# A change to a kernel

A Trainium2 kernel in Tile. Each change is traced through the code before it is run; then its result is given, and at the end why.

## The inputs

From the reference program:

~~~python
D_MODEL = 1024
BATCH = 1
SEQ = 1024
DEPTH = 1
MEM_LEN = 256
EPS = 1e-6
GLA_HEADS = 4
GLA_DK = 64
GLA_DV = 128
GLA_RANK = 16
GLA_TAU = 16.0
GLA_CHUNK = 64
SWA_HEADS = 8
SWA_KV_HEADS = 2
SWA_DH = 64
WINDOW = 128
REL_BUCKETS = 32
REL_MAX_DIST = 128
CROSS_HEADS = 4
CROSS_DH = D_MODEL // CROSS_HEADS
D_FF = 2816
CONV_WIDTH = 3
GLA_KW = GLA_HEADS * GLA_DK
GLA_VW = GLA_HEADS * GLA_DV
SWA_QW = SWA_HEADS * SWA_DH
SWA_KVW = SWA_KV_HEADS * SWA_DH
D_MIX = GLA_VW + SWA_QW
IN_SPLITS = (GLA_KW, GLA_KW, GLA_VW, GLA_VW, GLA_RANK, SWA_QW, SWA_KVW, SWA_KVW)
D_IN = 2320
kernel_name = "hybrid_gla_swa_parallel_heads"
_drawn_inputs = setup_inputs
def setup_inputs(seed: int = 0) -> dict:
    key = jax.random.key(seed)
    ks = jax.random.split(key, 24)
    f32 = jnp.float32
    def nrm(k, shape, scale):
        return jax.random.normal(k, shape, f32) * scale
    def gain(k, shape):
        return 1.0 + 0.02 * jax.random.normal(k, shape, f32)
    return {
        "x": nrm(ks[0], (BATCH, SEQ, D_MODEL), 1.0),
        "mem": nrm(ks[1], (BATCH, MEM_LEN, D_MODEL), 1.0),
        "norm_mix": gain(ks[2], (DEPTH, D_MODEL)),
        "w_in": nrm(ks[3], (DEPTH, D_MODEL, D_IN), D_MODEL ** -0.5),
        "w_alpha": nrm(ks[4], (DEPTH, GLA_RANK, GLA_KW), GLA_RANK ** -0.5),
        "b_alpha": nrm(ks[5], (DEPTH, GLA_KW), 0.1),
        "gla_gain": gain(ks[6], (DEPTH, GLA_DV)),
        "rel_bias": nrm(ks[7], (REL_BUCKETS, SWA_HEADS), 0.5),
        "sinks": nrm(ks[8], (DEPTH, SWA_HEADS), 0.5),
        "w_out": nrm(ks[9], (DEPTH, D_MIX, D_MODEL), D_MIX ** -0.5),
        "norm_cross": gain(ks[10], (DEPTH, D_MODEL)),
        "norm_mem": gain(ks[11], (DEPTH, D_MODEL)),
        "w_q_c": nrm(ks[12], (DEPTH, D_MODEL, D_MODEL), D_MODEL ** -0.5),
        "w_k_c": nrm(ks[13], (DEPTH, D_MODEL, D_MODEL), D_MODEL ** -0.5),
        "w_v_c": nrm(ks[14], (DEPTH, D_MODEL, D_MODEL), D_MODEL ** -0.5),
        "w_o_c": nrm(ks[15], (DEPTH, D_MODEL, D_MODEL), D_MODEL ** -0.5),
        "norm_ffn": gain(ks[16], (DEPTH, D_MODEL)),
        "w_up": nrm(ks[17], (DEPTH, D_MODEL, 2 * D_FF), D_MODEL ** -0.5),
        "conv_w": nrm(ks[18], (DEPTH, CONV_WIDTH, 2 * D_FF), CONV_WIDTH ** -0.5),
        "conv_b": nrm(ks[19], (DEPTH, 2 * D_FF), 0.01),
        "w_down": nrm(ks[20], (DEPTH, D_FF, D_MODEL), D_FF ** -0.5),
        "norm_final": gain(ks[21], (D_MODEL,)),
    }
def setup_inputs(seed=0):
    import zlib
    import numpy as np
    out = dict(_drawn_inputs(seed))
    spreads = {}
    factors = {'norm_mix': 3.032,
     'b_alpha': 2.792,
     'gla_gain': 6.208,
     'sinks': 28.939,
     'norm_cross': 8.0,
     'norm_mem': 8.0,
     'norm_ffn': 12.017,
     'conv_b': 24.029,
     'norm_final': 7.523}
    for name, (base, spread) in spreads.items():
        noise = np.random.default_rng([zlib.crc32(name.encode()), seed]).standard_normal(out[name].shape)
        drawn = base * np.exp(spread * noise) if base else spread * noise
        out[name] = __import__('jax').numpy.asarray(drawn.astype(out[name].dtype))
    for name, factor in factors.items():
        out[name] = (out[name] * factor).astype(out[name].dtype)
    return out
~~~

## The kernel

This version passes the check below. Parts that the changes do not touch are left out, as marked.

~~~python
import math
from contextlib import ExitStack, contextmanager
import numpy as np
import concourse.bass as bass
import concourse.tile as tile
from concourse import mybir
from concourse.masks import make_identity
F32 = mybir.dt.float32
F32R = mybir.dt.float32r
BF16 = mybir.dt.bfloat16
I32 = mybir.dt.int32
AF = mybir.ActivationFunctionType
# ... lines 13 to 15 left out
P = 128
T = 1024
D = 1024
NT = T // P
NK = D // P
MEM = 256
DFF = 2816
NJ = DFF // P
EPS = 1e-6
BUCKETS = 32
NREL = 383
# ... lines 27 to 33 stand in the diff
    m = np.zeros((BUCKETS + 1, NREL), np.float32)
    for i in range(NREL):
        n = 255 - i
        if not 0 <= n < 128:
            m[BUCKETS, i] = 1.0
# ... lines 39 to 44 left out
class Layer:
    def __init__(self, ctx, tc, a, out):
        self.tc, self.nc, self.a, self.out = tc, tc.nc, a, out
        e = ctx.enter_context
        self.const = e(tc.tile_pool(name="const", bufs=1))
# ... lines 50 to 56 left out
    def pool(self, name, side="left"):
        with self.tc.tile_pool(name=name, bufs=1, side=side, reuse_waits="tile") as p:
            yield lambda tag, shape=(P, T), dt=F32, bufs=1: p.tile(list(shape), dt, name=self.name(tag), tag=tag,
                                                                  bufs=bufs)
    def wslot(self, s, shape=(P, NK, P)):
        return self.wnew("w", shape, F32R, NW)
    def stage(self, shape=(P, NK, P)):
        return self.wnew("st", shape, F32, 3)
    def small(self, s, shape, dt=F32, bufs=3):
        return self.tiny.tile(list(shape), dt, name=self.name(s), tag=s, bufs=bufs)
    def bc_tile(self, s):
        return self.const.tile([P, T], F32, name=self.name(s), tag="bc", bufs=1)
    @contextmanager
    def banks(self, **roles):
        with self.tc.tile_pool(name=self.name("psum"), bufs=1, space=PSUM, reuse_waits="tile") as self.psum:
            self.roles = roles
            yield
    def bank(self, role):
        return self.psum.tile([P, 512], F32, name=self.name("ps" + role), tag=role, bufs=self.roles[role])
    def split(self, src, hi, lo, gain=None):
        nc = self.nc
        if gain is None:
            h = nc.scalar.copy(out=hi, in_=src)
            l = nc.vector.tensor_tensor(out=lo, in0=src, in1=hi.bitcast(F32), op=ALU.subtract)
        else:
            h = nc.scalar.mul(out=hi, in_=src, mul=gain)
# ... lines 83 to 101 stand in the diff
        mm(out, lhsT=lh, rhs=rl, start=False, stop=False)
        mm(out, lhsT=ll, rhs=rh, start=False, stop=stop)
    def proj_t(self, w, act, evac, order=range(NK), role="F"):
        hi, lo = w
        order = list(order)
        for h in range(2):
            ps = self.bank(role)
            for k in order:
                xh, xl = act(k, h)
                self.mm3(ps, hi[:, k], lo[:, k], xh, xl, k == order[0], k == order[-1])
            evac(slice(512 * h, 512 * h + 512), ps)
    @staticmethod
    def whole(tiles):
        return lambda k, h: tuple(t[:, 512 * h:512 * h + 512] for t in tiles[k])
    def rsqrt(self, dst, ssq, n, width):
        nc = self.nc
        for f in self.rsqrt_steps(dst, ssq, n, width):
            f()
    def rsqrt_steps(self, dst, ssq, n, width):
# ... lines 121 to 124 left out
        def guess():
            nc.vector.tensor_scalar(out=v, in0=ssq, scalar1=1.0 / n, scalar2=EPS, op0=ALU.mult, op1=ALU.add)
            nc.scalar.activation(out=t, in_=v, func=AF.Ln)
            nc.scalar.activation(out=y, in_=t, func=AF.Exp, scale=-0.5)
        def newton():
            nc.vector.tensor_tensor(out=t, in0=y, in1=y, op=ALU.mult)
            nc.vector.tensor_tensor(out=t, in0=t, in1=v, op=ALU.mult)
            nc.vector.tensor_scalar(out=t, in0=t, scalar1=-0.5, scalar2=1.5, op0=ALU.mult, op1=ALU.add)
            nc.vector.tensor_tensor(out=dst, in0=y, in1=t, op=ALU.mult)
        return guess, newton
    def sumsq(self, src, acc, n):
        junk = self.const.tile([P, T], BF16, name=self.name("junk"), tag="junk", bufs=1)
        self.nc.scalar.activation(out=junk[:, :n], in_=src, func=AF.Square, accum_out=acc)
    def broadcast_rows(self, cols, bc, halves=(0, 1), role="O"):
        nc = self.nc
        for h in halves:
            ps = self.bank(role)
            for i in range(4):
                nc.tensor.matmul(ps[:, i * P:(i + 1) * P], rhs=self.ident, start=True, stop=True,
                                 lhsT=cols[:, 4 * h + i:4 * h + i + 1].to_broadcast([P, P]))
            nc.scalar.copy(out=bc[:, 512 * h:512 * h + 512], in_=ps)
    def rstd_of_sum(self, sq):
        nc = self.nc
        ps = self.bank("O")
        for i in range(NT):
            nc.tensor.matmul(ps[:, i:i + 1], lhsT=sq[:, i * P:(i + 1) * P], rhs=self.ones[:, 0:1],
                             start=True, stop=True)
        r = self.small("rstd", [P, NT])
        self.rsqrt(r, ps[:, :NT], D, NT)
        return r
    def act_set(self, s, after):
        with self.tc.issue_after(after.ins):
            self.nc.scalar.preload_act_table_set(s)
    def constants(self):
        nc, a, const = self.nc, self.a, self.const
        nc.scalar.preload_act_table_set(EXP_LN)
        self.ident = const.tile([P, P], F32, name="ident")
        make_identity(nc, self.ident)
        self.ones = const.tile([P, P], F32, name="ones")
        nc.vector.memset(self.ones, 1.0)
        rows = [("norm_mix", a["norm_mix"], 8), ("norm_mem", a["norm_mem"], 8), ("norm_cross", a["norm_cross"], 8),
                ("norm_ffn", a["norm_ffn"], 8), ("gla_gain", a["gla_gain"], 1), ("conv_b", a["conv_b"], 44),
                ("cw0", a["conv_w"][:, 0], 44), ("cw1", a["conv_w"][:, 1], 44), ("cw2", a["conv_w"][:, 2], 44)]
        self.vec = const.tile([P, 2 * P], F32, name="vec")
# ... lines 169 to 180 stand in the diff
        nc.tensor.transpose(ps[:, :at], v[:at, :], self.ident[:at, :at])
        nc.vector.tensor_copy(out=self.vec[:, base:base + at], in_=ps[:, :at])
        self.vec_at += at
    def masks(self, keep):
        nc, const = self.nc, self.const
        self.mask_cum = keep("mask_cum", [P, P], F32)
        self.mask_rev = keep("mask_rev", [P, P], F32)
        self.mask_att = keep("mask_att", [P, P], I32)
        for m in (self.mask_cum, self.mask_rev):
            nc.gpsimd.memset(m, 1.0 / 16)
            nc.gpsimd.memset(m[0:64, 64:128], 0.0)
            nc.gpsimd.memset(m[64:128, 0:64], 0.0)
        nc.gpsimd.affine_select(out=self.mask_cum, in_=self.mask_cum, pattern=[[1, P]], compare_op=ALU.is_ge,
                                fill=0.0, base=0, channel_multiplier=-1)
# ... lines 195 to 200 stand in the diff
    def swa_bias(self, new):
        nc, a = self.nc, self.a
        oh = new("oh", [BUCKETS + 1, NREL])
        nc.sync.dma_start(out=oh, in_=a["onehot"])
        rel = self.small("rel", [BUCKETS + 1, 8], bufs=1)
        nc.vector.memset(rel[BUCKETS:BUCKETS + 1], NEG)
        nc.sync.dma_start(out=rel[:BUCKETS], in_=a["rel_bias"])
        ps = self.bank("O")
# ... lines 209 to 211 left out
        line = self.dram.tile([8, NREL], F32, name="line")
        nc.gpsimd.dma_start(out=line, in_=sb)
        skew = self.dram.tile([8, P * NREL], F32, name="skew")
        for g in range(2):
            hs = slice(4 * g, 4 * g + 4)
            nc.sync.dma_start(out=skew[hs].rearrange("h (q i) -> h q i", i=NREL),
                              in_=line[hs].unsqueeze(1).to_broadcast([4, P, NREL]))
        src = skew[:, 127:127 + P * (NREL - 1)].rearrange("h (q i) -> q h i", i=NREL - 1)
        self.bias = [new("bias", [P, 4, 256], bufs=2) for _ in range(2)]
        for g in range(2):
            nc.sync.dma_start(out=self.bias[g], in_=src[:, 4 * g:4 * g + 4, 0:256])
        srow = self.small("srow", [1, 8], bufs=1)
        nc.sync.dma_start(out=srow, in_=a["sinks"])
        ps = self.bank("O")
# ... lines 226 to 232 left out
        nc.vector.tensor_scalar(out=self.nsink, in0=self.sink, scalar1=-1.0, scalar2=None, op0=ALU.mult)
    def memory(self, new):
        nc, a = self.nc, self.a
        rows = []
        for i in range(2):
            t = self.stage((P, T))
            nc.sync.dma_start(out=t, in_=a["mem"][0, i * P:(i + 1) * P, :])
            rows.append(t)
        ssq = self.small("mssq", [P, 2], bufs=1)
        r = self.small("mrs", [P, 2], bufs=1)
        for i in range(2):
            self.sumsq(rows[i], ssq[:, i:i + 1], T)
# ... lines 245 to 252 stand in the diff
                for i in range(2):
                    nc.tensor.transpose(ps[:, (2 * q + i) * P:(2 * q + i + 1) * P],
                                        rows[i][:, (k + q) * P:(k + q + 1) * P], self.ident)
            for q in range(2):
                self.split(ps[:, q * MEM:(q + 1) * MEM], mh[k + q], ml[k + q], self.v("norm_mem", k + q))
        self.k_d = self.dram.tile([4, P, T], F32, name="k_d")
        self.v_d = self.dram.tile([4, P, T], F32, name="v_d")
        def save(src, d, part):
            t = new("la", [P, 2, MEM], F32R, 4)
            self.split(src, t[:, 0], t[:, 1])
            dst = d.rearrange("p (s x m) -> p s x m", s=2, x=2)[:, :, part]
            nc.gpsimd.dma_start(out=dst, in_=t.bitcast(F32))
        yield
        wv = a["w_v_c"][0].rearrange("(kt p) c -> p kt c", p=P)
        for c in range(0, 4, 2):
# ... lines 268 to 276 stand in the diff
                    for i in range(2):
                        for q in range(2):
                            save(ps[i][:, q * MEM:(q + 1) * MEM], self.v_d[c + q], i)
                yield
        for h in range(4):
            for d in range(2):
                ps = self.bank("O")[:, :MEM]
                wh, wl = self.load_cols(a["w_k_c"][0], (2 * h + d) * P)
                for k in range(NK):
                    self.mm3(ps, wh[:, k], wl[:, k], mh[k], ml[k], k == 0, k == NK - 1)
                save(ps, self.k_d[h], d)
                yield
    def load_x(self, keep, new, rows):
        for i in rows:
# ... lines 291 to 332 stand in the diff
        w = self.a["w_in"][0].rearrange("(kt p) c -> p kt c", p=P)
        hs, ls = [], []
        for g in range(ks.start, ks.stop, step):
            m = min(step, ks.stop - g)
            pieces, at = [], 0
# ... lines 338 to 350 stand in the diff
        evac(i, ps)
    def rows_a(self, keep, new):
        nc = self.nc
        self.ga = keep("ga", [P, NT, 16])
        self.sv = new("sv", [P, NT, P])
        self.gva = keep("gva", [P, NT, P])
        def evac(i, ps):
            r = self.rstd[:, i:i + 1]
            nc.scalar.mul(out=self.ga[:, i], in_=ps[:, 0:16], mul=r)
# ... lines 360 to 375 stand in the diff
            self.nc.vector.tensor_scalar(out=self.gvb[i // 2][:, i % 2], in0=ps[:, :384],
                                         scalar1=self.rstd[:, i:i + 1], scalar2=None, op0=ALU.mult)
        n, hs, ls = self.row_weights([(640, 384)], range(4, NK), lambda s, sh: new("wg", sh, F32R, 8))
        for i in range(NT):
            self.row_tile(i, (n, first[1] + hs, first[2] + ls), evac)
    def gla_v(self, i, h):
        return self.gva[:, i] if h == 0 else self.gvb[i // 2][:, i % 2, P * (h - 1):P * h]
    def gate_silu(self, after):
        with self.tc.issue_after(after.ins):
            for t in self.gr:
                last = self.nc.scalar.activation(out=t, in_=t, func=AF.Silu)
        self.act_set(EXP_LN, last)
    def cols_in(self, t, w, scale):
        for _ in self.cols_parts(t, w, scale):
            pass
        return t
    def cols_parts(self, t, w, scale):
        hi, lo = w
        for h in range(2):
            sl = slice(512 * h, 512 * h + 512)
            ps = self.bank("F")
            for k in range(NK):
                xh, xl = self.xact(k, h)
                self.mm3(ps, hi[:, k], lo[:, k], xh, xl, k == 0, k == NK - 1)
            self.nc.vector.scalar_tensor_tensor(out=t[:, sl], in0=ps, scalar=scale, in1=self.rstd_bc[:, sl],
                                                op0=ALU.mult, op1=ALU.mult)
            yield
    def cols_gla(self, keep):
        w = self.a["w_in"][0]
        self.gk, self.gq, self.gr = [], [], []
        for tiles, tag, c0, n, scale in ((self.gr, "gr", 1024, 4, 1.0), (self.gk, "gk", 256, 2, 1.0),
                                         (self.gq, "gq", 0, 2, 0.125)):
# ... lines 408 to 423 stand in the diff
        nc.scalar.dma_start(out=wal[:16], in_=a["w_alpha"][0])
        nc.scalar.dma_start(out=wal[16:17], in_=a["b_alpha"])
        at = new("att", [17, T])
        nc.vector.memset(at, 1.0)
        for h in range(2):
            ps = self.bank("S")
            for i in range(4):
                nc.tensor.transpose(ps[:16, i * P:(i + 1) * P], self.ga[:, 4 * h + i], self.ident)
            nc.vector.tensor_copy(out=at[:16, 512 * h:512 * h + 512], in_=ps[:16])
        self.la = []
        for g in range(NT // 2):
            ps = self.bank("S")
            for i in range(2):
                nc.tensor.matmul(ps[:, 256 * i:256 * i + 256], lhsT=at[:, (2 * g + i) * P:(2 * g + i + 1) * P],
# ... lines 438 to 441 left out
            nc.scalar.activation(out=e, in_=e, func=AF.Exp, scale=-1.0)
# ... lines 443 to 445 left out
            self.la.append(la)
    def gla_decays(self, new):
        nc = self.nc
        self.ke = []
        for g in range(NT // 2):
            pg = self.bank("S")
# ... lines 452 to 457 left out
            pk = self.bank("S")
            for i in range(2):
                for t in range(2):
                    c = 256 * i + P * t
                    nc.tensor.transpose(pk[:, c:c + P], self.gk[t][:, (2 * g + i) * P:(2 * g + i + 1) * P], self.ident)
            nc.vector.tensor_tensor(out=kf, in0=pk, in1=kf, op=ALU.mult)
            self.ke.append(ke)
        self.dec = new("dec", [P, 2, 16])
        for h in range(2):
            sl = slice(512 * h, 512 * h + 512)
            for t in range(2):
                ps = self.bank("S")
# ... lines 470 to 472 left out
                                     rhs=self.mask_cum, start=True, stop=True)
                eb, en = new("eb", [P, 512], bufs=2), new("eb", [P, 512], bufs=2)
                nc.scalar.activation(out=eb, in_=ps, func=AF.Exp)
                nc.scalar.activation(out=en, in_=ps, func=AF.Exp, scale=-1.0)
                nc.vector.tensor_copy(out=self.dec[:, t, 8 * h:8 * h + 8],
# ... lines 478 to 484 stand in the diff
        self.att2 = new("att", [P, 2, 4, P])
# ... lines 486 to 498 stand in the diff
                    self.gla_output(i - 2, o, new)
                for _ in range(late):
                    next(memory)
                po = self.gla_products(i, states)
                if i + 2 < NT:
                    states = self.gla_states(i + 2, states[4], new)
                    self.gla_attention(i + 2)
                o = self.gla_norm(po, new)
            for _ in memory:
                pass
            self.gla_output(NT - 2, o, new)
        for u in range(2):
            for h in range(2):
                hi, lo = self.og[u][h]
                for t in range(2):
                    self.mix[2 * u + t, h] = (hi[:, t], lo[:, t])
    def gla_states(self, i, state, new):
        nc = self.nc
        ps = [self.bank("S").rearrange("p (q t v) -> p q t v", q=2, t=2) for _ in range(2)]
# ... lines 518 to 525 left out
        for n in range(4):
            nxt = new("S", [P, 2, P], bufs=5)
            for t in range(2):
                nc.vector.scalar_tensor_tensor(out=nxt[:, t], in0=state[:, t],
                                               scalar=self.dec[:, t, 2 * i + n:2 * i + n + 1],
                                               in1=ps[n % 2][:, n // 2, t], op0=ALU.mult, op1=ALU.add)
            state = nxt
            states.append(nxt)
        return states
    def gla_attention(self, i):
        nc = self.nc
        pa = [self.bank("S").rearrange("p (n i) -> p n i", n=4) for _ in range(2)]
        for q in range(2):
            tk = slice((i + q) * P, (i + q + 1) * P)
            for h in range(4):
                t, p = h // 2, h % 2
                pr = slice(64 * p, 64 * p + 64)
                nc.tensor.matmul(pa[p][:, 2 * q + t], lhsT=self.gk[t][pr, tk], rhs=self.gq[t][pr, tk],
                                 start=True, stop=True)
        mask = self.mask_att.unsqueeze(1).to_broadcast([P, 4, P])
        for p in range(2):
            nc.vector.copy_predicated(out=self.att2[:, p], mask=mask, data=pa[p])
    def gla_products(self, i, states):
        mm = self.nc.tensor.matmul
        po = [self.bank("F").rearrange("p (n v) -> p n v", n=4) for _ in range(2)]
        for q in range(2):
            for t in range(2):
                for p in range(2):
                    first = q == t == 0
                    mm(po[p][:, 2 * q + t], lhsT=self.att2[:, p, 2 * q + t], rhs=self.gla_v(i + q, 2 * t + p),
                       start=first, stop=False, skip_group_check=not first)
        for q in range(2):
            for t in range(2):
                for c, p in ((0, 0), (1, 1), (0, 1), (1, 0)):
                    pr = slice(64 * p, 64 * p + 64)
                    c0 = (i + q) * P + 64 * c
                    mm(po[p][64 * c:64 * c + 64, 2 * q + t], lhsT=self.gq[t][pr, c0:c0 + 64],
                       rhs=states[2 * q + c][pr, t], start=False, stop=True, skip_group_check=q + t > 0)
        return po
    def gla_norm(self, po, new):
        nc = self.nc
        ssq = self.small("gssq", [P, 8])
        for p in range(2):
            sq = new("lse", [P, 512], bufs=2).rearrange("p (n v) -> p n v", n=4)
            nc.scalar.activation(out=sq, in_=po[p], func=AF.Square)
            nc.vector.tensor_reduce(out=ssq[:, 4 * p:4 * p + 4], in_=sq, axis=mybir.AxisListType.X, op=ALU.add)
        r = self.small("grs", [P, 8])
        self.rsqrt(r, ssq, P, 8)
        o = [new("o", [P, 4, P], bufs=2) for _ in range(2)]
# ... lines 575 to 578 left out
    def gla_output(self, i, o, new):
        nc = self.nc
        tk = slice(i * P, (i + 2) * P)
        sl = slice((i % 4) * P, (i % 4 + 2) * P)
        for u in range(2):
# ... lines 584 to 591 left out
            hi, lo = self.og[u][i // 4]
            self.split(gated, hi[:, :, sl], lo[:, :, sl])
    def swa(self, new, fill):
        nc = self.nc
        self.ow_d = self.dram.tile([2, 2, 2, P, T], F32, name="ow_d")
        with self.tc.manual_schedule(engines={mybir.EngineType.PE}):
            probs, last = self.swa_softmax(0, new)
            for b in range(NT):
# ... lines 600 to 603 left out
                pts = self.swa_transposed(b, done, new)
# ... lines 605 to 616 left out
        ps = [[self.bank("S").rearrange("p (t k) -> p t k", t=2) for _ in range(2)] for _ in range(2)]
# ... lines 618 to 651 left out
    def swa_transposed(self, b, probs, new):
        nc = self.nc
        out = []
        for j in range(self.swa_keys(b)[1] // P):
            for g in range(2):
# ... lines 657 to 660 left out
                pts = new("pts", [P, 512], bufs=9)
# ... lines 662 to 664 left out
    def swa_values(self, b, pts, new):
# ... lines 666 to 675 left out
        for s, t in enumerate(ow):
            for u in range(2):
                dst = self.ow_d[s, u, b // 4].rearrange("p (t q) -> p t q", t=2)[:, :, (b % 4) * P:(b % 4 + 1) * P]
                src = t[:, 256 * u:256 * u + 256].bitcast(F32).rearrange("p (t q) -> p t q", t=2)
                nc.gpsimd.dma_start(out=dst, in_=src)
    def swa_mix(self):
        for h in range(2):
            for u in range(2):
                hi, lo = (self.xnew("x", [P, 2, 512], F32R, 16) for _ in range(2))
# ... lines 685 to 688 left out
    def mix_out(self, new, hcnew):
# ... lines 690 to 694 left out
        for j in range(NK):
            c = slice(j * P, (j + 1) * P)
            pieces = [(lambda t: t[:, 0:4], w[0:512, c].rearrange("(kt p) c -> p kt c", p=P))]
# ... lines 698 to 702 left out
            def evac(sl, ps, j=j):
                res = new("res", [P, 512], bufs=3)
                nc.sync.dma_start(out=res, in_=self.xt_d[j, :, sl])
                hi, lo = self.hc[j // 2][sl.start // 512]
# ... lines 707 to 719 left out
    def add_residual(self, ps, res, ss, first, hi, lo, gain, new):
# ... lines 721 to 726 left out
        else:
            sq = new("sq", [P, 512], bufs=2)
            nc.scalar.activation(out=sq, in_=res, func=AF.Square)
            nc.vector.tensor_tensor(out=ss, in0=ss, in1=sq, op=ALU.add)
    def cross(self, new, cpnew, o8):
# ... lines 732 to 738 left out
        for h in range(4):
# ... lines 740 to 744 left out
            for d in range(2):
                def evac(sl, ps, d=d):
# ... lines 747 to 749 left out
            for n in range(2):
                pth, ptl = new("pt", [P, 2, 512], F32R, 4), new("pt", [P, 2, 512], F32R, 4)
                for g in range(2 * n, 2 * n + 2):
                    ps = self.bank("S").rearrange("p (i k) -> p i k", i=2)
                    for i in range(2):
                        tk = slice((2 * g + i) * P, (2 * g + i + 1) * P)
# ... lines 756 to 763 left out
                    for i in range(2):
                        nc.scalar.activation(out=pr[:, i], in_=ps[:, i], func=AF.Exp, bias=mx[:, i:i + 1],
                                             scale=rs[:, 2 * g + i:2 * g + i + 1], accum_out=den[:, i:i + 1])
# ... lines 767 to 774 left out
                    sl = slice(256 * (g % 2), 256 * (g % 2) + 256)
# ... lines 776 to 783 left out
    def cross_out(self, new, sqnew, o8, hcnew):
        nc, a = self.nc, self.a
        sp = []
        for t, (tag, bufs) in zip(self.oc, [("q", 8)] * 4 + [("kv", 4)] * 2 + [("pt", 4)] * 2):
            hi, lo = new(tag, dt=F32R, bufs=bufs), new(tag, dt=F32R, bufs=bufs)
# ... lines 789 to 814 left out
    def ffn_norm(self, anew):
        self.ab = {}
        for h, kh in ((1, 0), (1, 1), (0, 0), (0, 1)):
            sl = slice(512 * h, 512 * h + 512)
# ... lines 819 to 841 left out
    def ffn_split_sums(self, hcnew, which):
        for n, half in which:
            parts = [self.act_part(hcnew, half) for _ in range(2)]
            dst = [(t[0][:, q], t[1][:, q]) for t in parts for q in range(2)]
# ... lines 846 to 850 left out
    def up_plain(self, w, new):
        act = self.paired(self.u)
        us = [new("uy", bufs=4) for _ in range(2)]
        for h in range(2):
            for (wh, wl), u, role in zip(w, us, "FS"):
# ... lines 856 to 858 left out
                sl = slice(512 * h, 512 * h + 512)
                self.nc.vector.tensor_tensor(out=u[:, sl], in0=ps, in1=self.bc[:, sl], op=ALU.mult)
        return us
    def up_weights(self, j, wnew):
        nc = self.nc
        tt = nc.vector.tensor_tensor
        src = self.a["w_up"][0].rearrange("(kt p) c -> p kt c", p=P)
# ... lines 866 to 868 left out
        def parts(t, slot):
            hi, lo = slot(), slot()
# ... lines 871 to 882 left out
    def up_winograd(self, j, weights, new, xnew):
# ... lines 884 to 894 left out
        p1, p6, p5 = (self.bank("FS"[j % 2]) for _ in range(3))
        t0, t1s = slice(0, 512), slice(512, 1024)
        product(p1, b11, self.ab[0, 0], True)
        nc.scalar.copy(out=v1, in_=p1)
# ... lines 899 to 901 left out
        nc.scalar.copy(out=ug[:, t0], in_=p1)
# ... lines 903 to 927 left out
    def down_loads(self, pre, hcnew):
        nc, n = self.nc, NJ // 2
        slots = iter([lambda: pre("pre", [P, 2, 512], F32, 6)] * 6 + [lambda: hcnew("act0", [P, 2, 512], F32, 8)] * 8 +
                     [lambda: hcnew("act1", [P, 2, 512], F32, 8)] * 8 +
                     [lambda: self.dnew("res", [P, 2, 512], F32, 17)] * 17)
        a = {(h, kh): [None] * n for h in range(2) for kh in range(2)}
        b = {(kh, c): [None] * n for kh in range(2) for c in range(2)}
        def fetch(x, key, k, tile, count):
            x[key][k:k + count] = [tile[:, q] for q in range(count)]
            if x is a:
                src = self.g_d[n * key[1] + k:n * key[1] + k + count, :, 512 * key[0]:512 * key[0] + 512]
                src = src.rearrange("k p t -> p k t")
            else:
                src = self.a["w_down"][0, (n * key[0] + k) * P:(n * key[0] + k + count) * P,
# ... lines 942 to 956 left out
    def ffn_down(self, pre, hcnew):
        nc, n = self.nc, NJ // 2
        tt = nc.vector.tensor_tensor
        sub, add, mult = ALU.subtract, ALU.add, ALU.mult
# ... lines 961 to 972 left out
        def product(ps, left, right, first, before=(), later=(), ops=(), tail=1):
            def step(i, k, g, w):
                tk = slice(i * P, (i + 1) * P)
# ... lines 976 to 1014 left out
        def row_factors(t, count):
            ssq, r = self.small("fssq", [P, 4])[:, :count], self.small("frs", [P, 4])[:, :count]
            guess, newton = self.rsqrt_steps(r, ssq, D, count)
            def first():
                tt(out=ssq, in0=acc[:, t:t + count, 0], in1=acc[:, t:t + count, 1], op=add)
                guess()
            return r, [first, newton]
        def finish(t, r, done, dc, todo, tc):
            def f():
                nc.scalar.mul(out=done, in_=done, mul=r)
                nc.sync.dma_start(out=self.out[0, t * P:(t + 1) * P, 512 * dc:512 * dc + 512], in_=done)
                sl = slice(512 * tc, 512 * tc + 512)
                nc.vector.scalar_tensor_tensor(out=todo, in0=todo, scalar=r, in1=nfin[:, sl], op0=mult, op1=mult)
                nc.scalar.dma_start(out=self.out[0, t * P:(t + 1) * P, sl], in_=todo)
            return f
        def take(gen, count):
            for _ in range(count):
                next(gen, None)
# ... lines 1033 to 1040 left out
        yield
        nc.sync.dma_start(out=nfin, in_=self.a["norm_final"].rearrange("(o d) -> o d", o=1).to_broadcast([P, D]))
# ... lines 1043 to 1049 left out
        x = [self.bank(r) for r in "TOFS"]
        c11 = [self.dnew("c11", [P, 512], F32, 4) for _ in range(4)]
        c12 = [self.dnew("c12", [P, 512], F32, 4) for _ in range(4)]
# ... lines 1053 to 1055 left out
        y = [self.bank(r) for r in "FSFS"]
# ... lines 1057 to 1063 left out
        def s1(k):
            comb(a21[k], a21[k], a22[k], add)
            comb(a11[k], a21[k], a11[k], sub)
            return a21[k]
        def c11_done(i, ps):
            nc.scalar.copy(out=c12[i], in_=ps)
            half_row(c12[i], c11[i], i, 0)()
        done = [lambda i=i, ps=y[i]: nc.scalar.copy(out=c12[i], in_=ps) for i in range(4)]
        late = [half_row(c12[i], c11[i], i, 0) for i in range(4)]
        y = [self.bank(r) for r in "FSFS"]
# ... lines 1074 to 1078 left out
        product(x, lambda k: a11[k], t2, False, later=late+[gain(c11[i], 0) for i in range(4)])
# ... lines 1080 to 1082 left out
        before = [snapshot(x[i], c22[i], 4 + i, 1) for i in range(4)]
# ... lines 1084 to 1099 left out
            r, steps = row_factors(i, 1)
            for f in steps:
                f()
            finish(i, r, c11[i], 0, c12[i], 1)()
    def run(self):
# ... lines 1105 to 1130 stand in the diff
            o8 = o8s.enter_context(self.pool("o8"))
# ... lines 1132 to 1138 stand in the diff
                with self.pool("sq") as sqnew:
                    self.cross_out(new, sqnew, o8, hcnew)
            pres = ExitStack()
            with self.pool("a", "right") as anew, self.pool("u", "right") as new, \
                    self.pool("wx", "right") as wnew:
                with o8s:
                    self.bc = self.bc_tile("rbf")
                    self.broadcast_rows(self.rf, self.bc, role="T")
                    us = self.up_plain(self.plain_weights(0), new)
                    self.ffn_norm(anew)
                    for j in range(1, NPLAIN):
                        weights = self.plain_weights(j)
# ... lines 1151 to 1153 left out
                        us = self.up_plain(weights, new)
                    self.ffn_split_sums(hcnew, ((2, 0), (1, 0)))
                    weights = self.up_weights(NPLAIN, wnew)
                    self.ffn_split_sums(hcnew, ((3, 1), (4, 1)))
                    silu = self.ffn_up(NPLAIN - 1, us, new)
                pre = pres.enter_context(self.pool("pre"))
                with self.pool("xy") as xnew:
                    for j in range(NPLAIN, NJ):
                        if j > NPLAIN:
                            weights = self.up_weights(j, wnew)
                        us = self.up_winograd(j, weights, new, xnew)
                        if j == NJ - 1:
                            down = self.ffn_down(pre, hcnew)
                            next(down)
                        silu = self.ffn_up(j, us, new)
            self.act_set(EXP_LN, silu)
            with wstack, hcs, pres, self.pool("res") as self.dnew:
                list(down)
_INS = ["x", "mem", "norm_mix", "w_in", "w_alpha", "b_alpha", "gla_gain", "rel_bias", "sinks", "w_out",
        "norm_cross", "norm_mem", "w_q_c", "w_k_c", "w_v_c", "w_o_c", "norm_ffn", "w_up", "conv_w", "conv_b",
        "w_down", "norm_final"]
def build(shapes):
# ... lines 1176 to 1178 left out
    out = nc.dram_tensor("out_0_dram", (1, T, D), F32, kind="ExternalOutput").ap()
    with tile.TileContext(nc) as tc, ExitStack() as ctx:
        Layer(ctx, tc, a, out).run()
    return nc
def kernel(**inputs):
    from concourse.bass_utils import run_bass_kernel_spmd
    arrays = {n: np.ascontiguousarray(inputs[n]) for n in _INS}
    arrays["onehot"] = rel_onehot()
    nc = build({n: v.shape for n, v in arrays.items()})
    r = run_bass_kernel_spmd(nc, [{f"in_{n}_dram": v for n, v in arrays.items()}], core_ids=[0])
    return r.results[0]["out_0_dram"]
~~~

## The check

Each version is built for the chip and then run in the instruction-level simulator with its race detector on. The run must end, and the outputs must be finite and agree with the reference within bounds. A version can fail by a data race, a semaphore race, a deadlock, NaN or inf, wrong values, a read of memory that it has not written, or a refusal by the build. The simulator fills memory that was never written with NaN and refuses most reads of bytes that still belong to an earlier tile. Tile gives a tile its slot at its first write; tiles of one tag take their slots in the order in which the code first writes them, while other ready work may be reordered; a deadlock over slots is found when the kernel is built.

## Change 1, to the kernel above

~~~diff
--- before.py
+++ after.py
@@ -27,7 +27,6 @@
 NW = 6
 NPLAIN = 3
 AHEAD = 2
-GROUPS = (1, 1, 2, 2, 2)
 EXP_LN = "natural_log_exp_and_others"
 NEG = -1e30
 def rel_onehot():
@@ -83,19 +82,22 @@
             l = nc.vector.scalar_tensor_tensor(out=lo, in0=src, scalar=gain, in1=hi.bitcast(F32),
                                                op0=ALU.mult, op1=ALU.subtract)
         return h, l
-    def load(self, pieces, shape=(P, NK, P), alloc=None, parts=1):
+    def load(self, pieces, shape=(P, NK, P), alloc=None, parts=1, gains=None):
         st = self.stage(shape)
         for dst, src in pieces:
             self.nc.sync.dma_start(out=dst(st), in_=src)
+        if gains is not None:
+            self.nc.vector.tensor_tensor(out=st, in0=st, in1=gains.unsqueeze(2).to_broadcast(list(shape)),
+                                         op=ALU.mult)
         alloc = alloc or self.wslot
         hi, lo = alloc("wh", shape), alloc("wl", shape)
         n = shape[1] // parts
         for c in range(0, shape[1], n):
             self.split(st[:, c:c + n], hi[:, c:c + n], lo[:, c:c + n])
         return hi, lo
-    def load_cols(self, w, c0):
+    def load_cols(self, w, c0, gains=None):
         src = w.rearrange("(kt p) c -> p kt c", p=P)[:, :, c0:c0 + P]
-        return self.load([(lambda t: t, src)])
+        return self.load([(lambda t: t, src)], gains=gains)
     def mm3(self, out, lh, ll, rh, rl, start, stop):
         mm = self.nc.tensor.matmul
         mm(out, lhsT=lh, rhs=rh, start=start, stop=False)
@@ -169,12 +171,12 @@
         self.col = {}
         self.vec_rows = rows
         self.vec_at = 0
-    def vectors(self, group, new):
+    def vectors(self, group, new, queue):
         nc, base = self.nc, self.vec_at
         v = new("vrows", [P, P], bufs=2)
         at = 0
         for nm, src, n in group:
-            nc.gpsimd.dma_start(out=v[at:at + n, :], in_=src.rearrange("o (n p) -> (o n) p", p=P))
+            queue.dma_start(out=v[at:at + n, :], in_=src.rearrange("o (n p) -> (o n) p", p=P))
             self.col[nm] = base + at
             at += n
         ps = self.bank("O")
@@ -195,6 +197,9 @@
         nc.gpsimd.affine_select(out=self.mask_rev, in_=self.mask_rev, pattern=[[-1, P]], compare_op=ALU.is_gt,
                                 fill=0.0, base=0, channel_multiplier=1)
         nc.vector.tensor_scalar(out=self.mask_att, in0=self.mask_cum, scalar1=16.0, scalar2=None, op0=ALU.mult)
+    def mix_gains(self, k, n):
+        c = self.col["norm_mix"] + k
+        return self.vec[:, c:c + n]
     def v(self, nm, i=0):
         c = self.col[nm] + i
         return self.vec[:, c:c + 1]
@@ -245,8 +250,8 @@
         self.rsqrt(r, ssq, D, 2)
         for i in range(2):
             nc.scalar.mul(out=rows[i], in_=rows[i], mul=r[:, i:i + 1])
-        parts = [[new("wg", [P, 3, MEM], F32R, 8) for _ in range(3)] for _ in range(2)]
-        mh, ml = ([p[k // 3][:, k % 3] for k in range(NK)] for p in parts)
+        parts = [[new("wg", [P, 3, MEM], F32R, 8) for _ in range(2)] for _ in range(3)]
+        mh, ml = ([parts[k // 3][s][:, k % 3] for k in range(NK)] for s in range(2))
         for k in range(0, NK, 2):
             ps = self.bank("O")
             for q in range(2):
@@ -268,9 +273,9 @@
             ps = [self.bank("O") for _ in range(2)]
             for k in range(0, NK, 2):
                 wh, wl = self.load([(lambda t: t, wv[:, k:k + 2, 256 * c:256 * c + 512])], (P, 2, 512))
-                for q in range(2):
-                    for i in range(2):
-                        tk = slice(i * P, (i + 1) * P)
+                for i in range(2):
+                    tk = slice(i * P, (i + 1) * P)
+                    for q in range(2):
                         self.mm3(ps[i], mh[k + q][:, tk], ml[k + q][:, tk], wh[:, q], wl[:, q], k + q == 0,
                                  k + q == NK - 1)
                 if k == NK - 2:
@@ -291,42 +296,34 @@
             t = keep("gr", (P, T), bufs=4) if i < 4 else new("prob", (P, T), bufs=4)
             self.nc.sync.dma_start(out=t, in_=self.a["x"][0, i * P:(i + 1) * P, :])
             self.xr.append(t)
-    def prepare_x(self, new):
+    def prepare_x(self):
         nc = self.nc
         ssq = self.small("ssq", [P, NT], bufs=1)
         self.rstd = self.const.tile([P, NT], F32, name="rstd_x")
         self.rstd_bc = self.bc_tile("rbx")
+        xh, xl = (self.xnew("x" + s, (P, NK, T), F32R) for s in "hl")
+        self.x = [(xh[:, k], xl[:, k]) for k in range(NK)]
+        self.xact = self.whole(self.x)
+        for i in range(NT):
+            tk = slice(i * P, (i + 1) * P)
+            for k in range(0, NK, 4):
+                ps = self.bank("S").rearrange("p (k t) -> p k t", k=4)
+                for q in range(4):
+                    nc.tensor.transpose(ps[:, q], self.xr[i][:, (k + q) * P:(k + q + 1) * P], self.ident)
+                h, l = self.split(ps, xh[:, k:k + 4, tk], xl[:, k:k + 4, tk])
+            with self.tc.issue_after(h.ins), self.tc.issue_after(l.ins):
+                self.sumsq(self.xr[i], ssq[:, i:i + 1], T)
+                if i % 2:
+                    self.rsqrt(self.rstd[:, i - 1:i + 1], ssq[:, i - 1:i + 1], D, 2)
+            yield
+    def save_x(self, new):
         self.xt_d = self.dram.tile([NK, P, T], F32, name="xt_d")
-        self.x = [(self.xnew("x", dt=F32R, bufs=16), self.xnew("x", dt=F32R, bufs=16)) for _ in range(NK)]
-        self.xact = self.whole(self.x)
-        self.x_copies = []
-        at = 0
-        for n in GROUPS:
-            sl = slice(at * P, (at + n) * P)
-            m = 4 // n
-            for k in range(0, NK, m):
-                ps = self.bank("S")
-                for q in range(m):
-                    for i in range(n):
-                        c = (q * n + i) * P
-                        nc.tensor.transpose(ps[:, c:c + P], self.xr[at + i][:, (k + q) * P:(k + q + 1) * P], self.ident)
-                xt = new("pts", [P, 512], bufs=9)
-                copy = nc.scalar.copy if k // m % 2 else nc.vector.tensor_copy
-                self.x_copies.append(copy(out=xt, in_=ps))
-                nc.gpsimd.dma_start(out=self.xt_d[k:k + m, :, sl].rearrange("k p t -> p k t"),
-                                    in_=xt.rearrange("p (k t) -> p k t", k=m))
-                for q in range(m):
-                    hi, lo = self.x[k + q]
-                    h, l = self.split(xt[:, q * n * P:(q + 1) * n * P], hi[:, sl], lo[:, sl],
-                                      self.v("norm_mix", k + q))
-            with self.tc.issue_after(h.ins), self.tc.issue_after(l.ins):
-                for i in range(at, at + n):
-                    self.sumsq(self.xr[i], ssq[:, i:i + 1], T)
-                self.rsqrt(self.rstd[:, at:at + n], ssq[:, at:at + n], D, n)
-            yield range(at, at + n)
-            at += n
-            if at % 4 == 0:
-                self.broadcast_rows(self.rstd, self.rstd_bc, [at // 4 - 1])
+        for k, (hi, lo) in enumerate(self.x):
+            for h in range(2):
+                sl = slice(512 * h, 512 * h + 512)
+                t = new("pts", [P, 512], bufs=9)
+                self.nc.vector.tensor_tensor(out=t, in0=hi[:, sl].bitcast(F32), in1=lo[:, sl].bitcast(F32), op=ALU.add)
+                self.nc.gpsimd.dma_start(out=self.xt_d[k, :, sl], in_=t)
     def row_weights(self, cols, ks=range(NK), alloc=None):
         n = sum(m for _, m in cols)
         step = 4096 // (4 * n)
@@ -338,13 +335,13 @@
             for c0, c in cols:
                 pieces.append((lambda t, at=at, c=c: t[:, :, at:at + c], w[:, g:g + m, c0:c0 + c]))
                 at += c
-            h, l = self.load(pieces, (P, m, n), alloc)
+            h, l = self.load(pieces, (P, m, n), alloc, gains=self.mix_gains(g, m))
             hs += [h[:, q] for q in range(m)]
             ls += [l[:, q] for q in range(m)]
         return n, hs, ls
-    def row_tile(self, i, weights, evac):
+    def row_tile(self, i, weights, evac, role="F"):
         n, hs, ls = weights
-        ps = self.bank("F")
+        ps = self.bank(role)
         tk = slice(i * P, (i + 1) * P)
         for k, (xh, xl) in enumerate(self.x):
             self.mm3(ps[:, :n], xh[:, tk], xl[:, tk], hs[k], ls[k], k == 0, k == NK - 1)
@@ -360,16 +357,16 @@
             for d, c in ((self.sv, 16), (self.gva, 144)):
                 nc.vector.tensor_scalar(out=d[:, i], in0=ps[:, c:c + P], scalar1=r, scalar2=None, op0=ALU.mult)
         self.xr = []
-        self.load_x(keep, new, range(1))
-        groups = self.prepare_x(new)
-        group = next(groups)
-        with self.tc.issue_after(self.x_copies[0].ins), self.tc.issue_after(self.x_copies[1].ins):
-            weights = self.row_weights([(1536, 16), (2192, 128), (512, 128)])
-        self.load_x(keep, new, range(1, NT))
-        while group:
-            for i in group:
-                self.row_tile(i, weights, evac)
-            group = next(groups, None)
+        weights = self.row_weights([(1536, 16), (2192, 128), (512, 128)])
+        self.load_x(keep, new, range(NT))
+        tiles = self.prepare_x()
+        with self.tc.manual_schedule(engines={mybir.EngineType.PE}):
+            next(tiles)
+            for i in range(NT):
+                if i < NT - 1:
+                    next(tiles)
+                self.row_tile(i, weights, evac, "FO"[i % 2])
+        self.broadcast_rows(self.rstd, self.rstd_bc)
     def rows_b(self, new, first):
         self.gvb = [new("gvb", [P, 2, 384], bufs=4) for _ in range(NT // 2)]
         def evac(i, ps):
@@ -408,16 +405,16 @@
             for t in range(n):
                 dst = keep(tag, bufs=n)
                 tiles.append(dst)
-                yield from self.cols_parts(dst, self.load_cols(w, c0 + P * t), scale)
+                yield from self.cols_parts(dst, self.load_cols(w, c0 + P * t, self.mix_gains(0, NK)), scale)
     def cols_swa(self, new):
         w = self.a["w_in"][0]
-        self.sk = self.cols_in(new("sk"), self.load_cols(w, 2064), 1.0)
+        self.sk = self.cols_in(new("sk"), self.load_cols(w, 2064, self.mix_gains(0, NK)), 1.0)
         self.sq = []
         wr = w.rearrange("(kt p) c -> p kt c", p=P)
         for t in range(4):
             pieces = [(lambda s, g=g: s[:, :, 64 * g:64 * g + 64],
                        wr[:, :, 1552 + 256 * g + 64 * t:1552 + 256 * g + 64 * t + 64]) for g in range(2)]
-            self.sq.append(self.cols_in(new("sq", bufs=4), self.load(pieces), 0.125))
+            self.sq.append(self.cols_in(new("sq", bufs=4), self.load(pieces, gains=self.mix_gains(0, NK)), 0.125))
     def gla_gates(self, new):
         nc, a = self.nc, self.a
         wal = new("wal", [17, 256])
@@ -478,7 +475,7 @@
                                       in_=eb.rearrange("p (n c) -> p n c", c=64)[:, :, 63])
                 nc.vector.tensor_tensor(out=self.gq[t][:, sl], in0=self.gq[t][:, sl], in1=eb, op=ALU.mult)
                 nc.vector.tensor_tensor(out=self.gk[t][:, sl], in0=self.gk[t][:, sl], in1=en, op=ALU.mult)
-    def gla(self, new):
+    def gla(self, new, memory):
         nc = self.nc
         self.og = [[tuple(self.xnew("x", [P, 2, 512], F32R, 16) for _ in range(2)) for _ in range(2)]
                    for _ in range(2)]
@@ -486,13 +483,11 @@
         nc.vector.memset(self.att2, 0.0)
         state = new("S", [P, 2, P], bufs=5)
         nc.vector.memset(state, 0.0)
-        memory = self.memory(new)
-        next(memory)
         with self.tc.manual_schedule(engines={mybir.EngineType.PE}):
             states = self.gla_states(0, state, new)
             self.gla_attention(0)
             o = None
-            for i, (early, late) in zip(range(0, NT, 2), ((2, 0), (2, 2), (2, 2), (2, 1))):
+            for i, (early, late) in zip(range(0, NT, 2), ((2, 0), (2, 2), (2, 2), (2, 2))):
                 for _ in range(early):
                     next(memory)
                 if i:
@@ -1105,26 +1100,33 @@
         self.mix = {}
         wstack, psums = ExitStack(), ExitStack()
         self.wnew = wstack.enter_context(self.pool("wpool", "right"))
-        with self.pool("xpool", "right") as self.xnew:
+        xs = ExitStack()
+        with xs:
+            self.xnew = xs.enter_context(self.pool("xpool", "right"))
             with self.pool("keep") as keep:
-                with self.pool("p1") as new, self.banks(F=3, S=4, O=1):
-                    self.constants()
-                    self.vectors(self.vec_rows[:1], new)
+                psums.enter_context(self.banks(F=2, S=4, O=2))
+                self.constants()
+                with self.pool("p1") as new:
+                    self.vectors(self.vec_rows[:1], new, self.nc.scalar)
+                    self.masks(keep)
                     self.rows_a(keep, new)
-                    self.vectors(self.vec_rows[1:7], new)
-                    self.vectors(self.vec_rows[7:], new)
-                    self.masks(keep)
+                    self.vectors(self.vec_rows[1:7], new, self.nc.gpsimd)
+                    self.vectors(self.vec_rows[7:], new, self.nc.gpsimd)
                     self.swa_bias(new)
                     self.cols_swa(new)
+                    self.save_x(new)
                     self.gate_silu(self.swa(new, self.cols_gla(keep)))
                     first = self.row_weights([(640, 384)], range(4))
-                with self.pool("p2") as new, self.banks(F=2, S=4, O=2):
+                with self.pool("p2") as new:
                     self.gla_gates(new)
                     self.gla_decays(new)
+                    memory = self.memory(new)
+                    next(memory)
                     self.rows_b(new, first)
-                    self.gla(new)
+                    xs.close()
+                    self.xnew = xs.enter_context(self.pool("mix", "right"))
+                    self.gla(new, memory)
                     self.swa_mix()
-            psums.enter_context(self.banks(F=3, S=3, T=1, O=1))
             hcs, o8s = ExitStack(), ExitStack()
             hcs.enter_context(self.pool("shift"))("shift", [P, 296])
             hcnew = hcs.enter_context(self.pool("hc"))
@@ -1132,7 +1134,8 @@
             with self.pool("p3") as new:
                 self.mix_out(new, hcnew)
         self.g_d = self.dram.tile([NJ, P, T], F32, name="g_d")
-        with psums:
+        psums.close()
+        with self.banks(F=3, S=3, T=1, O=1):
             with self.pool("p4", "right") as new:
                 with self.pool("cp") as cpnew:
                     self.cross(new, cpnew, o8)
~~~

### Trace

1. Hunks, in order.
- `GROUPS` goes.
- `load` and `load_cols` gain `gains`: a Vector multiply in place on stage tag `st`.
- `vectors` takes a DMA queue.
- `mix_gains` reads `self.vec`.
- `memory` regroups `parts`: six tiles [P,3,256] of tag `wg`, bufs 8, as three hi/lo pairs. Its V loop swaps `i` and `q`.
- `prepare_x` uses two tiles, `xh` and `xl`, [P,8,1024], and stores raw x. `save_x` writes `xt_d` later.
- `row_weights` passes gains, `row_tile` takes a role, and `rows_a` is reordered with PE manually scheduled.
- `cols_gla` and `cols_swa` pass gains.
- `gla` receives `memory`, and its last count pair becomes (2,2).
- `run`: one PSUM pool F=2, S=4, O=2 through p3; masks earlier; `memory` started before `rows_b`; xpool closed and pool `mix` opened before `gla`.

2. Gains. Is `self.vec` written under the right columns before the first read? `self.vectors(self.vec_rows[:1], new, self.nc.scalar)` precedes `rows_a`, sets `self.col["norm_mix"]` to 0, and copies PSUM to `vec[:, 0:8]`. Column k at partition p is norm_mix[128k+p], and the weight view `(kt p) c -> p kt c` puts row 128·kt+p at the same place. For `row_weights` with n=272, step is 4096//1088 = 3, so (g,m) is (0,3), (3,3), (6,2), and `mix_gains(g, m)` matches each. The multiply has three SBUF operands at partition 0, fp32, with output equal to input element by element. Legal, and the values agree with scaling x instead.

3. `prepare_x`. Trip i=0: k=0 and 4, each four 128-column transposes into one 2 KiB S bank; the split writes `xh[:, 0:4, 0:128]` with matching shapes. In `rows_a`, one `next` before the loop and seven in trips i=0 to 6 give eight yields, enough for i=7. `row_tile` at i=0 reads token columns 0:128, written in the first `next`; i=3 reads 384:512, written by the fourth. `rstd` is written at odd i for two columns: row 0 needs column 0, written in trip 1, and `next` for tile 1 comes before `row_tile(0)`. Row 6 reads column 6, written with tile 7, also already traced. This closes.

4. `save_x`. Does the residual lose its meaning? The old `xt` was raw x transposed; now hi + lo restores raw x, because the gain moved to the weights. `xt_d[k, :, sl]` is written on the gpsimd queue and read in `mix_out`; Tile carries that dependency on the DRAM tile.

5. xpool to `mix`. xpool takes 2 × 32 KiB per partition; `mix` takes 16 × 4 KiB, the same 64 KiB. `rows_b`, the last printed reader of `self.x`, is traced before `xs.close()`. xpool is the newest right-side pool there, since wpool is below it and p2 is on the left by default.

6. PSUM roles. 2+4+2 = 8 banks, and `psums.close()` comes before the 3+3+1+1 pool. `mix_out` now runs without role T. Its printed call sites do not name T, and lines 690 to 694 and 707 to 719 are left out, so this stays open without evidence against it. The softmax and value lines of `swa` that might hold F banks are left out too.

7. Tag `wg` in p2. The code now runs
`memory = self.memory(new)`, `next(memory)`, `self.rows_b(new, first)`.
No `yield` in `memory` precedes the splits, so `next(memory)` traces all eight k: k//3 is 0,0,0,1,1,1,2,2, and all three pairs are first written. That takes slots for six `wg` tiles of 3 × 256 × 4 = 3072 bytes.
`rows_b` then calls `row_weights([(640, 384)], range(4, NK), lambda s, sh: new("wg", sh, F32R, 8))`. Here step is 4096//1536 = 2, so g=4 and g=6, each allocating a hi and a lo: four more `wg` tiles. The demand is 6 + 4 = 10 against 8 slots.

8. Does anything free two slots in time? g=4 takes slots seven and eight. The tiles of g=6 need a release among the six `parts`, because the g=4 tiles are also read by the same row tiles up to i=7. When are `parts` released? `mh[k]`, `ml[k]` for every k are read by the V projection for c=0 and 2, and again by the K projection `self.mm3(ps, wh[:, k], wl[:, k], mh[k], ml[k], ...)` up to h=3, d=1. These lie behind the first yield and are traced only by `next(memory)` inside `gla` and the closing `for _ in memory`. So each pair lives until the last K projection.

9. Could those projections run ahead of `rows_b`? They are matmuls inside `with self.tc.manual_schedule(engines={mybir.EngineType.PE})`, so PE takes them in code order. Before the later ones stands `po = self.gla_products(0, states)`, whose matmuls use `rhs=self.gla_v(i + q, 2 * t + p)`; for heads 1 to 3 that is `self.gvb[i // 2]`. `gvb` is written by the evacuation in `rows_b`, after a `row_tile` that loops over all eight k, including hs[6] and hs[7], which live in the g=6 tiles. In the first trip only `next(memory)` twice precedes `gla_products(0)`, far short of the last K projection.

10. The ring: g=6 `wg` write waits for a `parts` release; the release waits for the last K projection; that waits on PE behind `gla_products(0)`; that waits for `gvb`; `gvb` waits for row tiles reading g=6. Could the slots be granted to `rows_b` first? Tiles of one tag are first written in code order, and `memory` writes its six first. In the old order, `rows_b` took four and `memory` took four more, its last two waiting for row tiles that needed nothing from `memory`. The reversal closes the ring.

11. Remaining: the yields of `memory` number 1 + 4 + 8 if the left-out loop bodies hold to the printed `yield` per pair of k or less; the final `for _ in memory` drains leftovers only, so the exact count affects exhaustion of `next`. With one yield per (c), 2 + 8 + the first gives fewer than the calls, but the printed `yield` sits inside the k loop at its indentation: 2 × 4 + 8 = 16 after the first. Calls: 2+0+2+2+2+2+2+2 = 14. No exhaustion.

12. Weighing. Gains, x layout, residual and pool swap close. The unprinted bank roles remain an unproved risk. The `wg` ring of ten tiles over eight slots holds on every schedule and would be found when slots are assigned at build, as a deadlock.

Verdict before the run: it deadlocks (chance of passing: 4 in 100).

### Result

The version deadlocked.

~~~text
DeadlockException: Deadlock detected!
Tile psF457_2507 (needed by I-2508, InstMatmult from kernel.py::103) is waiting for a slot of tag 'F' of pool 'psum1' (bufs=2); all of that tag's slots are held by psF455_2455, psF456_2481.
Tile wg453_2451 (needed by I-2453, InstTensorCopy from kernel.py::78) is waiting for a slot of tag 'wg' of pool 'p2' (bufs=8); all of that tag's slots are held by wg435_2393, wg436_2394, wg437_2395, wg438_2396, wg439_2397, wg440_2398, wg450_2444, wg451_2445.
Tile w487_2745 (needed by I-2747, InstTensorCopy from kernel.py::78) is waiting for a slot of tag 'w' of pool 'wpool' (bufs=6); all of that tag's slots are held by w380_2210, w381_2211, w383_2217, w384_2218, w484_2727, w485_2728.
Tile st511_2875 (needed by I-2876, InstDMACopy from kernel.py::88) is waiting for a slot of tag 'st' of pool 'wpool' (bufs=3); all of that tag's slots are held by st452_2448, st486_2743, st508_2857.
If the tiles on a line above must be live at the same time, raise bufs= for their tag or give some of them another tag.
  line 1190, in kernel: nc = build({n: v.shape for n, v in arrays.items()})
  line 1183, in build: with tile.TileContext(nc) as tc, ExitStack() as ctx:
~~~

## Trying a fix

Steps 7 to 10 already found this: `wg453_2451` is the hi tile of g=6 in `rows_b`, and the eight held slots are the six `parts` (`wg435` to `wg440`) plus g=4's `wg450` and `wg451`. A repair has to let `rows_b` take its four first.

~~~diff
--- before.py
+++ after.py
@@ -1121,7 +1121,7 @@
                     self.gla_gates(new)
                     self.gla_decays(new)
+                    self.rows_b(new, first)
                     memory = self.memory(new)
                     next(memory)
-                    self.rows_b(new, first)
                     xs.close()
                     self.xnew = xs.enter_context(self.pool("mix", "right"))
~~~

`rows_b` now takes four `wg` slots first and the first two pairs of `parts` take the other four. The last pair waits only for row tiles, which need nothing from `memory`, so the ring is open. The space total is unchanged, whereas bufs=10 would add 6 KiB per partition. The 14 `next` calls fit the 16 remaining yields. What remains is a second fault hidden so far: the pool swap, the left-out bank roles of `mix_out`, or precision. Chance of passing: 84 in 100.

The patched version passed the check.

The pass confirms the cause and shows that no second fault lay behind it for the check; the patched version was not run on a chip. The patch cures the fault: demand is still ten tiles over eight slots, but the later waits form no ring. It gives up starting `memory` ahead of `rows_b`, one part of the change, and keeps that start ahead of the swap to `mix`. The try's "A repair has to let `rows_b` take its four first" is too strict: the message also names a larger `bufs` or another tag, and neither was run. No run tested the other hunks alone.

## Why change 1 failed

Deciding rule, from the section on the check: tiles of one tag are first written in the order in which the code writes them. If earlier tiles hold slots that a later tile of the same tag needs, and their release depends on that later tile, the waits close a ring.

Before the change, `memory` was started inside `gla`, after `rows_b`. The weights had their slots first, and their release needed nothing from `memory`.

On a chip. The build stops while the instructions are being ordered, so no program exists and nothing reaches a chip.

The trace in hindsight. The forecast before the run was right, and steps 7 to 10 decided it.

Step 11 is false in "number 1 + 4 + 8 if the left-out loop bodies hold": the yields are 1 + 8 + 8 = 17, and those loop bodies are printed, in the diff and the kernel. The step itself then reaches the right 16 after the first, against 14 calls.

Step 6 left PSUM roles open because lines of `mix_out` and `swa` are left out. The patched version keeps F=2, S=4, O=2 there, so its pass settles that doubt for the check, along with the gains, the x layout and the swap to `mix`.

To carry over. When a generator's first step is moved ahead of another user of the same tag, add up the tiles of both against `bufs` and find who releases the earlier ones. If the sum exceeds `bufs`, and the release that the later user needs waits for results which that user can give only with the missing slots, the slots form a ring. The wait may come from data or, as here, also from the order on a manually scheduled engine.
